# A change to a kernel

A Trainium2 kernel in raw Bass. Each change is traced through the code before it is run; then its result is given, and at the end why.

## The inputs

From the reference program:

~~~python
D_MODEL = 1024
BATCH = 1
SEQ = 128
DEPTH = 1
DEC_BATCH = 1
DEC_SEQ = 512
PAST_LEN = 256
GRID_W = 64
D_MIX = D_MODEL
D_LRU = D_MIX // 2
LRU_BLOCKS = 8
LRU_BW = D_LRU // LRU_BLOCKS
LRU_C = 8.0
CONV_W = 4
CONV_LEFT = 2
D_HGRN = D_MIX - D_LRU
HG_HEADS = 4
HG_DK = D_HGRN // HG_HEADS
HG_DV = D_HGRN // HG_HEADS
CHUNK = 16
N_EXPERTS = 16
EC_CAPACITY_FACTOR = 2
D_EXPERT = D_MODEL
N_MOD = 6
IN_SIZES = (D_LRU, D_LRU, D_HGRN, D_HGRN, D_HGRN, D_HGRN, D_HGRN)
D_IN = sum(IN_SIZES)
EPS = 1e-6
kernel_name = "hybrid_rglru_hgrn2_ec_moe_diffusion_step"
_drawn_inputs = setup_inputs
def setup_inputs(seed: int = 0) -> dict:
    key = jax.random.key(seed)
    ks = jax.random.split(key, 32)
    f32 = jnp.float32
    nrm = lambda k, shape, s: jax.random.normal(k, shape, f32) * s
    u = jax.random.uniform(ks[14], (DEPTH, 2, D_LRU), f32, minval=0.9, maxval=0.999)
    a0 = u ** (1.0 / LRU_C)
    return {
        "x_prompt": nrm(ks[0], (BATCH, SEQ, D_MODEL), 1.0),
        "x_sample": nrm(ks[1], (DEC_BATCH, DEC_SEQ, D_MODEL), 1.0),
        "state_lru": nrm(ks[2], (DEC_BATCH, DEPTH, 2, D_LRU), 0.5),
        "state_hgrn": nrm(ks[3], (DEC_BATCH, DEPTH, 2, HG_HEADS, HG_DK, HG_DV), 0.5),
        "c": nrm(ks[4], (DEC_BATCH, D_MODEL), 1.0),
        "c_ctx": nrm(ks[5], (D_MODEL,), 1.0),
        "w_ada": nrm(ks[6], (DEPTH, D_MODEL, N_MOD * D_MODEL), 0.5 * D_MODEL ** -0.5),
        "b_ada": nrm(ks[7], (DEPTH, N_MOD * D_MODEL), 0.01),
        "norm_mix": 1.0 + nrm(ks[8], (DEPTH, D_MODEL), 0.02),
        "w_in": nrm(ks[9], (DEPTH, D_MODEL, D_IN), D_MODEL ** -0.5),
        "conv_w": nrm(ks[10], (DEPTH, CONV_W, D_LRU), CONV_W ** -0.5),
        "conv_b": nrm(ks[11], (DEPTH, D_LRU), 0.01),
        "lru_wa": nrm(ks[12], (DEPTH, 2, LRU_BLOCKS, LRU_BW, LRU_BW), LRU_BW ** -0.5),
        "lru_ba": nrm(ks[13], (DEPTH, 2, D_LRU), 0.01),
        "lru_wx": nrm(ks[15], (DEPTH, 2, LRU_BLOCKS, LRU_BW, LRU_BW), LRU_BW ** -0.5),
        "lru_bx": nrm(ks[16], (DEPTH, 2, D_LRU), 0.01),
        "lru_lambda": jnp.log(a0) - jnp.log1p(-a0),
        "norm_lru": 1.0 + nrm(ks[17], (DEPTH, D_LRU), 0.02),
        "hgrn_gamma": nrm(ks[18], (2, DEPTH + 1, D_HGRN), 0.5),
        "norm_hgrn": 1.0 + nrm(ks[19], (DEPTH, HG_DV), 0.02),
        "w_out": nrm(ks[20], (DEPTH, D_MIX, D_MODEL), D_MIX ** -0.5),
        "norm_ffn": 1.0 + nrm(ks[21], (DEPTH, D_MODEL), 0.02),
        "w_router": nrm(ks[22], (DEPTH, D_MODEL, N_EXPERTS), D_MODEL ** -0.5),
        "w_gate": nrm(ks[23], (DEPTH, N_EXPERTS, D_MODEL, D_EXPERT), D_MODEL ** -0.5),
        "w_up": nrm(ks[24], (DEPTH, N_EXPERTS, D_MODEL, D_EXPERT), D_MODEL ** -0.5),
        "w_down": nrm(ks[25], (DEPTH, N_EXPERTS, D_EXPERT, D_MODEL), D_EXPERT ** -0.5),
        "norm_final": 1.0 + nrm(ks[26], (D_MODEL,), 0.02),
    }
def setup_inputs(seed=0):
    import zlib
    import numpy as np
    out = dict(_drawn_inputs(seed))
    spreads = {}
    factors = {'state_lru': 4.627,
     'state_hgrn': 8.0,
     'norm_mix': 3.513,
     'lru_ba': 8.0,
     'lru_bx': 8.0,
     'norm_lru': 8.0,
     'norm_hgrn': 8.0,
     'norm_ffn': 7.726,
     'norm_final': 2.785}
    for name, (base, spread) in spreads.items():
        noise = np.random.default_rng([zlib.crc32(name.encode()), seed]).standard_normal(out[name].shape)
        drawn = base * np.exp(spread * noise) if base else spread * noise
        out[name] = __import__('jax').numpy.asarray(drawn.astype(out[name].dtype))
    for name, factor in factors.items():
        out[name] = (out[name] * factor).astype(out[name].dtype)
    return out
~~~

## The kernel

This version passes the check below. Parts that the changes do not touch are left out, as marked.

~~~python
import numpy as np
import concourse.bass as bass
from concourse import mybir
from contextlib import ExitStack
F32 = mybir.dt.float32
I32 = mybir.dt.int32
U32 = mybir.dt.uint32
ALU = mybir.AluOpType
ACT = mybir.ActivationFunctionType
AX = mybir.AxisListType
P = 128
D = 1024
KT = D // P
TS, TP = 512, 128
T = TS + TP
NT = T // P
# ... lines 17 to 19 left out
LT = 4
# ... lines 21 to 26 left out
EPS = 1e-6
SLOTS = 6
# ... lines 29 to 35 left out
AT_ONCE = ("c", "c_ctx", "norm_mix", "norm_ffn")
# ... lines 37 to 39 left out
    ROW0[_name] = _at
    _at += _rows
# ... lines 42 to 48 stand in the diff
for _what, _slot in LOADS:
    SLOT_OF[_what] = (_slot, TURNS[_slot])
    TURNS[_slot] += 1
# ... lines 52 to 59 stand in the diff
FILL += [[(IN_GR, 0), (IN_GR, 1)], [(IN_GR, 2), (IN_GR, 3)]]
HEAD0 = [(IN_Q, 0), (IN_OG, 0), (IN_FF, 0), (IN_FB, 0), (IN_V, 0)]
EARLY = FILL[1].pop(0)
USE = {item: n for n, item in enumerate(HEAD0 + [EARLY] + [item for fill in FILL for item in fill])}
# ... lines 64 to 67 left out
def program(nc, x_prompt, x_sample, state_lru, state_hgrn, c, c_ctx, w_ada, b_ada, norm_mix, w_in,
# ... lines 69 to 75 left out
    with ctx:
# ... lines 77 to 79 left out
        def sem(name):
            return ctx.enter_context(nc.semaphore(name))
        ring = sb("ring", [P, SLOTS, KT, 512])
# ... lines 83 to 90 left out
        ident = sb("ident", [P, P])
# ... lines 92 to 94 left out
        bv = sb("bv", [P, N_MODT])
        mods = sb("mods", [P, N_MODT, 2])
        mix_scale = sb("mix_scale", [P, KT, 2])
# ... lines 98 to 107 left out
        ada_sb = sb("ada_sb", [P, 2 * P])
        eps = sb("eps", [P, 1])
# ... lines 110 to 119 left out
        stat = sb("stat", [P, 4, NT])
# ... lines 121 to 131 left out
        p45, p67 = ps("p45"), ps("p67")
        hT = reg_a[:, :].rearrange("p (k t) -> p k t", k=KT)
        acc = reg_a[:, :].rearrange("p (i d) -> p i d", i=NT)
        yT = reg_b[:, :].rearrange("p (k t) -> p k t", k=KT)
        x_tok = reg_c[:, 0:NT * D].rearrange("p (i d) -> p i d", i=NT)
# ... lines 137 to 180 left out
        which = reg_d[:, 2 * D:2 * D + T]
# ... lines 182 to 204 left out
        hid_s = reg_b[:, 1280:1280 + D]
        hid_p = reg_b[:, 2304:2304 + 512]
        hsT = reg_b[:, 2816:2816 + D].rearrange("p (k n) -> p k n", k=KT)
        hpT = reg_b[:, 3840:3840 + 512].rearrange("p (m q) -> p m q", m=4)
        xg_s = reg_c[:, 0:D]
        xg_p = reg_c[0:32, D:2 * D]
# ... lines 211 to 216 stand in the diff
            if n < 2:
# ... lines 218 to 224 stand in the diff
            return p45[:, a:a + P]
        s_late, pe_late, x_norm_a = sem("late_params_loaded"), sem("late_param_columns"), sem("x_normed_by_act")
        s_par, s_wbd, s_consts = sem("params_loaded"), sem("gate_weights_loaded"), sem("consts_made")
        s_x = [sem(f"x_loaded{i}") for i in range(NT)]
        s_zero, pads_zero = sem("gate_weights_zeroed"), sem("conv_padding_zeroed")
        loaded = [sem(f"ring_loaded{s}") for s in range(SLOTS)]
        freed = [sem(f"ring_freed{s}") for s in range(SLOTS)]
        pe_cols, pv_done = sem("param_columns"), sem("param_columns_copied")
        cs_done = sem("cond_silu")
        ada_zero, adr_ps, adr_done = sem("mod_sums_zeroed"), sem("mod_rows_in_psum"), sem("mod_rows_copied")
        ada_ps, ada_add, mods_done = sem("mods_turned"), sem("mods_added"), sem("mods_done")
        rows_ps, rows_cp, rows_st = sem("mod_rows_turned"), sem("mod_rows_ready"), sem("mod_rows_stored")
# ... lines 237 to 243 stand in the diff
        gate_ps, gate_in = sem("gate_sums"), sem("gates_sigmoid")
        gates_done, a_done = sem("lru_gates"), sem("lru_decay")
# ... lines 246 to 289 left out
        def cols(name, a=0, b=None):
            n = ROWS_OF[name] if b is None else b
            return pv[:, ROW0[name] + a:ROW0[name] + n]
# ... lines 293 to 304 stand in the diff
                return [(slice(0, T), ap[:, 0:T])]
            return [(slice(0, TS), ap[:, 0:TS][:, ::-1]), (slice(TS, T), ap[:, TS:T][:, ::-1])]
        block = ctx.enter_context(nc.Block())
        @block.sync
        def _(sp_eng):
# ... lines 310 to 316 stand in the diff
                    sp_eng.wait_ge(freed[s], turn)
                src = {"ada": w_ada_v, "in": w_in_v, "out": w_out_v}[kind][:, :, i * 512:(i + 1) * 512]
                sp_eng.dma_start(ring[:, s], src).then_inc(loaded[s], 16)
            with sp_eng.Fori(0, PAIRS) as i:
                for m, kh, e in PAIR_LOADS:
                    s, turn = chunk(m, kh, e)
                    sp_eng.wait_ge(freed[s], i * 2 + turn)
                    wsrc = {"g": w_gate, "u": w_up, "d": w_down}[m][0]
                    src = wsrc[bass.ds(i * 2 + e, 1), kh * 512:(kh + 1) * 512, :]
                    sp_eng.dma_start(wide[:, s], src.rearrange("o (p k) n -> p (o k) n", p=P)).then_inc(loaded[s], 16)
            for e in range(2):
                for kind in range(2):
                    sp_eng.wait_ge(added[e][kind], 16 * (PAIRS - 1))
            for i in range(NT):
                sp_eng.dma_start(acc[:, i, :], sum_rows[i * P:(i + 1) * P, :]).then_inc(back, 16)
            for i in range(NT):
                sp_eng.wait_ge(f_y, i + 1)
                dst = y_sample[0, i * P:(i + 1) * P, :] if i < NT - 1 else y_prompt[0]
                sp_eng.dma_start(dst, acc[:, i, :]).then_inc(y_dma, 16)
            sp_eng.wait_ge(y_dma, NT * 16)
        @block.gpsimd
        def _(pool):
            nc.gpsimd.memset(eps[:, :], EPS).then_inc(s_consts, 1)
            nc.gpsimd.memset(ident[:, :], 0.0).then_inc(pool_step, 1)
            nc.gpsimd.memset(ones[:, :], 1.0).then_inc(s_consts, 1)
            pool.wait_ge(pool_step, 1)
            nc.gpsimd.affine_select(out=ident[:, :], in_=ident[:, :], compare_op=ALU.not_equal, fill=1.0, base=0,
                                    pattern=[[-1, P]], channel_multiplier=1).then_inc(s_consts, 1)
            nc.gpsimd.memset(causal[:, :], 1).then_inc(pool_step, 1)
            pool.wait_ge(pool_step, 2)
            nc.gpsimd.affine_select(out=causal[:, :], in_=causal[:, :], compare_op=ALU.is_ge, fill=0.0, base=0,
                                    pattern=[[1, P]], channel_multiplier=-1).then_inc(s_consts, 1)
            nc.gpsimd.memset(reg_e[:, :], 0.0).then_inc(s_zero, 1)
            pool.wait_ge(s_zero, 1)
            for name, r in ROWS_OF.items():
# ... lines 352 to 358 stand in the diff
                        src = w[0, d].rearrange("(j h) p e -> h p j e", h=2)[hf]
                        at = 64 * (hf ^ g)
                        pool.dma_start(wbd[at:at + 64, g, d, :, 64 * hf:64 * hf + 64], src).then_inc(s_wbd, 16)
# ... lines 362 to 370 stand in the diff
                if u == 0:
                    pool.wait_ge(lru_y, 1)
# ... lines 373 to 393 left out
            def rows_out(i):
# ... lines 395 to 397 left out
                nc.gpsimd.tensor_tensor(in_fours(h_tok[i % 2]), fours(acc[:, i, :]),
                                        stat[:, 3, i:i + 1].unsqueeze(2).unsqueeze(3).to_broadcast([P, 2, 4, P]), ALU.mult).then_inc(pool_step, 1)
# ... lines 400 to 404 left out
            pool.wait_ge(gr_y, LT)
# ... lines 406 to 420 left out
            for half in range(2):
                pool.sem_inc(freed[SLOT_OF[("out", half)][0]], 1)
# ... lines 423 to 426 left out
            for i in range(PAIRS - 1):
# ... lines 428 to 432 left out
                pool.indirect_dma_start(sum_rows, bass.IndirectOffsetOnAxis(row_s[0:CS, i:i + 1], 0), out_s[0:CS, :], None,
                                        compute_op=ALU.add).then_inc(added[0][0], 16)
                pool.wait_ge(added[0][0], 16 * (i + 1))
                pool.indirect_dma_start(sum_rows, bass.IndirectOffsetOnAxis(row_b[:, i:i + 1], 0), out_s[CS:2 * CS, :], None,
                                        compute_op=ALU.add).then_inc(added[1][0], 16)
                pool.wait_ge(out_done, 3 * i + 6)
                pool.indirect_dma_start(sum_rows, bass.IndirectOffsetOnAxis(row_p[0:CP, i:i + 1], 0), out_p[0:CP, :], None,
                                        compute_op=ALU.add).then_inc(added[0][1], 16)
                pool.wait_ge(added[0][1], 16 * (i + 1))
                pool.indirect_dma_start(sum_rows, bass.IndirectOffsetOnAxis(row_b[0:CP, 8 + i:9 + i], 0), out_p[32:32 + CP, :], None,
                                        compute_op=ALU.add).then_inc(added[1][1], 16)
# ... lines 444 to 450 left out
        def _(pe):
            def mm(out, lhsT, rhs, start=True, stop=True, **kw):
# ... lines 453 to 459 stand in the diff
                    pe.wait_ge(gate_in, 3 + n)
                else:
                    pe.wait_ge(empty[n % 2], n // 2)
            def project_sample(item, ks=range(KT)):
# ... lines 464 to 471 left out
            def project_prompt(item):
# ... lines 473 to 476 left out
                for k in range(KT):
                    r = mm(pa[n % 2][:, TS:T], ring[:, s, k, j * P:(j + 1) * P], hT[:, k, TS:T], k == 0, k == KT - 1)
                r.then_inc(full, 1)
                if j == HEADS - 1:
                    pe.wait_ge(full, n + 1)
                    pe.sem_inc(freed[s], 1)
            def project(item):
# ... lines 484 to 494 stand in the diff
                    for q in range(4):
# ... lines 496 to 536 stand in the diff
                        pe.sem_inc(freed[s], 1)
            def gates(j, d):
                n = 4 * j + 2 * d
                pe.wait_ge(conv_done, (2, 4, 7, 8)[j])
                if n == 0:
                    pe.wait_ge(s_wbd, 16 * 9)
                    pe.wait_ge(xr_in, LT)
                elif n == 2:
                    pe.wait_ge(xr_in, LT)
# ... lines 546 to 554 left out
            def lru_sum():
                pe.wait_ge(lsq_done, LT + 1)
                pe.wait_ge(gate_in, 4 * LT)
                mm(p45[:, 0:TS], ones[:, :], sq[0][:, 0:TS])
                mm(p45[:, TS:T], ones[:, :], sq[0][:, TS:T]).then_inc(ln_ps, 1)
                nc.tensor.transpose(p67[0:8, 0:P], lru_last[:, :, :].rearrange("p d j -> p (d j)"), ident[:, :]).then_inc(lst_ps, 1)
            def head_norm(h):
# ... lines 562 to 564 left out
                mm(p45[:, TS:T], ones[:, :], hn[:, TS:T]).then_inc(hn_ps, 1)
# ... lines 566 to 632 left out
            def gate_prompt(a, b):
# ... lines 634 to 640 left out
                if b == LT * KT:
                    r.then_inc(full, 1)
                    pe.wait_ge(full, N_USE + 1)
                    pe.sem_inc(freed[s], 1)
            def y_last(half, ks):
                s = SLOT_OF[("out", half)][0]
                for k in ks:
                    if k == LT and half == 0:
                        pe.wait_ge(empty[0], N_USE // 2 + 1)
                    elif k == 0:
                        pe.wait_ge(gr_y, LT + 1)
# ... lines 652 to 654 left out
            def y_sums(i, a, b):
                m = N_USE + i
                for n in range(a, b):
# ... lines 658 to 666 left out
                    if i == 0 and k < LT:
                        pe.wait_ge(gr_y, k + 1)
                    r = mm(pa[m % 2][:, half * 512:half * 512 + 512], yT[:, k, i * P:(i + 1) * P], ring[:, s, k, :],
                           at == 0, at == KT - 1)
# ... lines 671 to 703 stand in the diff
            project_sample(HEAD0[0], range(0, 4))
# ... lines 705 to 720 left out
            for u in range(UNITS):
# ... lines 722 to 727 left out
                elif u in ADA_UNIT:
                    pe.wait_ge(sc_done, NSC * u)
                if u in ADA_UNIT:
                    ada_sum(ADA_UNIT[u])
# ... lines 732 to 738 stand in the diff
                    for k in range(KT):
                        r = mm(p45[0:NE, 768:770], w_rt[:, k, :], mods[:, 3 * KT + k, :], k == 0, k == KT - 1)
# ... lines 741 to 839 left out
            mm(slots_in_s[0:CS, 16:24], idf_h[1], ident[0:NE, 1:NE:2]).then_inc(slots_ps, 1)
# ... lines 841 to 858 left out
            def add_rows(i):
# ... lines 860 to 862 left out
                for half in range(2):
                    cols = slice(512 * half, 512 * half + 512)
                    pe.wait_ge(out_done, 3 * PAIRS + (1 + half if i < 3 else 3))
                    if i < NT - 1:
                        r = mm(dst[:, cols], which[:, i * P:(i + 1) * P], out_s[:, cols])
                    else:
                        rows = slice(64 * half, 64 * half + 64)
                        r = mm(dst[:, cols], which[rows, TS:T], out_q[rows, :])
                    r.then_inc(oh_ps, 1)
            def pair(i, head, last=False):
# ... lines 873 to 879 stand in the diff
                        k = 4 * kh + k4
                        for q in range(P // SW):
                            rows = slice(q * SW, (q + 1) * SW)
                            w = wide[:, chunk(m, kh, q * SW // CS)[0], k4, cols]
                            r = mm(dst[rows, cols], xT[:, k, rows], w, k == 0, k == KT - 1)
                            if (m, kh, half, k4) == ("u", 1, 1, 3) and q % 2 == 1:
                                r.then_inc(freed[chunk(m, kh, q // 2)[0]], 1)
                    return r
                def prompt_sums(m, kh, xT, dst):
                    for k4 in range(4):
                        k = 4 * kh + k4
                        for q in range(4):
# ... lines 892 to 895 left out
                            if k4 == 3 and half == 1 and (m, kh) != ("u", 1):
                                r.then_inc(freed[s], 1)
# ... lines 898 to 991 left out
        def _(act):
            steps = [0]
            def chain(ins):
                steps[0] += 1
                ins.then_inc(act_step, 1)
                act.wait_ge(act_step, steps[0])
            def A(out, in_, f, **kw):
                return nc.scalar.activation(out, in_, f, **kw)
            for name in AT_ONCE:
                r = ROWS_OF[name]
# ... lines 1002 to 1046 stand in the diff
                    act.wait_ge(pads_zero, 1)
                if j >= 2:
# ... lines 1049 to 1052 left out
                A(xpad[j % 2][:, ns + CONV_LEFT:ns + CONV_LEFT + TP], four[j][:, TS:T], ACT.Copy).then_inc(xr_in, 1)
            for j in range(LT):
                conv_input(j)
            def lru_gates(j):
# ... lines 1057 to 1059 left out
                for d in range(2):
                    for g in range(2):
                        n = 4 * j + 2 * d + g
                        act.wait_ge(gate_ps, n + 1)
                        A((rg, ig)[g][b][d], gate_at(j, d, g)[:, 0:T], ACT.Sigmoid,
                          bias=col(("lru_ba", "lru_bx")[g], 4 * d + j)).then_inc(gate_in, 1)
                if j == 0:
                    act.wait_ge(sp_done, 1)
                for d in range(2):
                    act.wait_ge(gate_in, 4 * j + 2 * d + 1)
                    A(th[b][d], rg[b][d], ACT.Tanh, scale=sp[:, 3, 4 * d + j:4 * d + j + 1]).then_inc(gates_done, 1)
            def lru_exp(j):
                b = j % 2
                act.wait_ge(gates_done, 2 * j + 2)
                for d in range(2):
                    A(rg[b][d], rg[b][d], ACT.Exp, scale=sp[:, 4, 4 * d + j:4 * d + j + 1]).then_inc(a_done, 1)
            def lru_root(j):
                for d in range(2):
                    act.wait_ge(z_done, 2 * j + d + 1)
                    A(th[j % 2][d], th[j % 2][d], ACT.Sqrt).then_inc(sqrt_done, 1)
# ... lines 1080 to 1083 left out
            def projected(item):
# ... lines 1085 to 1087 left out
                src, e = pa[n % 2][:, 0:T], empty[n % 2]
# ... lines 1089 to 1194 left out
            def rows_in(count):
                act.wait_ge(xs_ps, count + 1)
                for k in range(KT // 2, KT):
                    r = A(xsT[:, k, :], p67[:, k * P:(k + 1) * P], ACT.Identity, bias=x_mod[:, 1, 0, k:k + 1],
                          scale=x_mod[:, 0, 0, k:k + 1])
                r.then_inc(xs_done, 1)
            for i in range(NT):
# ... lines 1202 to 1225 left out
                if i == NT - 2:
                    act.wait_ge(full, N_USE + 1)
                    A(gate_p, pa[0][:, 0:LT * P], ACT.Gelu_apprx_tanh).then_inc(empty[0], 1)
            def hidden(i):
# ... lines 1230 to 1233 left out
                s, turn = chunk("g", 1, 1)
                act.wait_ge(freed[s], i * 2 + turn + 1)
                A(in_fours(hid_p), fours(p45[:, 0:512]), ACT.Silu).then_inc(silu_done, 1)
                turned = ((hsT[:, 0:4, :].rearrange("p k n -> p (k n)"), pa[0][:, 0:512]),
                          (hpT.rearrange("p m q -> p (m q)"), pa[0][:, 512:1024]),
                          (hsT[:, 4:8, :].rearrange("p k n -> p (k n)"), p45[:, 0:512]))
                for n, (dst, src) in enumerate(turned):
                    act.wait_ge(ht2_ps, i * 3 + n + 1)
                    A(dst, src, ACT.Copy).then_inc(ht2_done, 1)
# ... lines 1243 to 1247 left out
            for i in range(NT):
# ... lines 1249 to 1251 left out
                A(h_tok[i % 2], acc[:, i, :], ACT.Square, accum_out=stat[:, 0, i:i + 1]).then_inc(f_ss, 1)
                act.wait_ge(f_ss, i + 1)
                A(stat[:, 2, i:i + 1], stat[:, 0, i:i + 1], ACT.Sqrt, bias=eps[:, 0:1], scale=1.0 / D).then_inc(f_std, 1)
        @block.vector
        def _(dve):
            steps = [0]
            def chain(ins):
                steps[0] += 1
                ins.then_inc(dve_step, 1)
                dve.wait_ge(dve_step, steps[0])
            V = nc.vector
# ... lines 1263 to 1312 stand in the diff
            gam = cols("hgrn_gamma").rearrange("p (d l h) -> p d l h", d=2, l=2)
            V.tensor_tensor(dgam[:, :].rearrange("p (d h) -> p d h", d=2), gam[:, :, 0, :], gam[:, :, 1, :],
# ... lines 1315 to 1323 left out
            for n in range(15, 0, -2):
                chain(V.tensor_tensor(acc8, acc8, w2, ALU.mult))
                chain(V.tensor_scalar(acc8, acc8, 1.0 / n, None, ALU.add))
            chain(V.tensor_tensor(acc8, acc8, w, ALU.mult))
            chain(V.tensor_scalar(acc8, acc8, 2.0, None, ALU.mult))
            chain(V.tensor_scalar(sp[:, 5, :], sp[:, 5, :], 0.0, None, ALU.max))
# ... lines 1330 to 1344 stand in the diff
                src_s = xpad[j % 2][:, 0:ns].rearrange("p (r w) -> p r w", r=ROWS)
                src_p = xpad[j % 2][:, ns:XP]
                dst_s = xc[j][:, 0:TS].rearrange("p (r w) -> p r w", r=ROWS)
                dst_p = xc[j][:, TS:T]
# ... lines 1349 to 1374 left out
            def lru_in(j):
                b = j % 2
                if j == 0:
                    dve.wait_ge(conv_done, LT + 2)
# ... lines 1379 to 1440 left out
            for u in range(UNITS):
# ... lines 1442 to 1492 left out
                V.tensor_copy(state_out[:, :], p67[:, 3 * P:4 * P]).then_inc(s_done, 1)
                if u == 5:
                    dve.wait_ge(ada_add, 12)
                    for n, j in ((0, 2), (1, 5)):
                        V.tensor_copy(row_cols[:, n, :, :].rearrange("p g k -> p k g"), mods[:, j * KT:(j + 1) * KT, :])
                    chain(V.tensor_scalar(ffn_scale[:, :, :], mods[:, 4 * KT:5 * KT, :], 1.0, None, ALU.add))
                    chain(V.tensor_tensor(ffn_scale[:, :, :], ffn_scale[:, :, :], cols("norm_ffn").unsqueeze(2).to_broadcast([P, KT, 2]),
                                          ALU.mult))
# ... lines 1501 to 1507 stand in the diff
                    V.tensor_tensor(stack[:, :], stack[:, :], ident[:, 96:96 + NE], ALU.add)
                    V.memset(w_rs[:, :, :, NE:32], 0.0)
                    for g in range(2):
                        r = V.tensor_tensor(w_rs[:, g, :, 0:NE], w_rt[:, :, :], ffn_scale[:, :, g:g + 1].to_broadcast([P, KT, NE]), ALU.mult)
# ... lines 1512 to 1516 left out
                V.copy_predicated(scT[:, 2 * P:T].rearrange("p (n t) -> p n t", n=3), causal3,
                                  p67[:, 640:1024].rearrange("p (n t) -> p n t", n=3)).then_inc(sc_done, 1)
# ... lines 1519 to 1522 left out
                if d == 0:
                    V.tensor_copy(o_sum[:, :], p67[:, 0:T]).then_inc(o_done, 1)
                else:
                    dve.wait_ge(o_done, u)
                    V.tensor_tensor(o_sum[:, 0:TS], o_sum[:, 0:TS], p67[:, 0:TS][:, ::-1], ALU.add)
                    V.tensor_tensor(o_sum[:, TS:T], o_sum[:, TS:T], p67[:, TS:T][:, ::-1], ALU.add).then_inc(o_done, 1)
# ... lines 1529 to 1531 left out
            def residual(i, half):
# ... lines 1533 to 1539 left out
                V.tensor_tensor(acc[:, i, cols_], acc[:, i, cols_], y_tmp[:, cols_], ALU.add).then_inc(acc_done, 1)
# ... lines 1541 to 1568 left out
            def turned(i):
# ... lines 1570 to 1660 left out
            def hidden(i):
# ... lines 1662 to 1664 left out
                for half in range(2):
                    if half == 0:
                        dve.wait_ge(u_ps2, i * 2 + 2)
                    else:
                        s, turn = chunk("u", 1, 1)
# ... lines 1670 to 1675 left out
            with dve.Fori(0, PAIRS - 1) as i:
# ... lines 1677 to 1686 left out
                s, turn = chunk("d", 1, 1)
# ... lines 1688 to 1720 left out
            def add_rows(i):
                src = (pa[0], p67, pa[1], p45, pa[0])[i]
# ... lines 1723 to 1733 left out
            def prompt_out():
                s, turn = chunk("d", 1, 1)
# ... lines 1736 to 1769 left out
~~~

## The check

Each version is built for the chip and then run in the instruction-level simulator with its race detector on. The run must end, and the outputs must be finite and agree with the reference within bounds. A version can fail by a data race, a semaphore race, a deadlock, NaN or inf, wrong values, a read of memory that it has not written, or a refusal by the build. The simulator fills memory that was never written with NaN and refuses most reads of bytes that still belong to an earlier tile.

## Change 1, to the kernel above

~~~diff
--- before.py
+++ after.py
@@ -42,7 +42,7 @@
 N_PARAM = _at
 N_MODT = 6 * KT
 IN_XR, IN_GR, IN_Q, IN_FF, IN_FB, IN_V, IN_OG = range(7)
-LOADS = [(("ada", 0), 0), (("ada", 2), 1), (("in", IN_XR), 4), (("ada", 1), 2), (("ada", 3), 3),
+LOADS = [(("ada", 0), 0), (("in", IN_XR), 4), (("ada", 1), 1), (("ada", 2), 2), (("ada", 3), 3),
          (("in", IN_Q), 5), (("in", IN_OG), 0), (("in", IN_FF), 1), (("in", IN_FB), 2), (("in", IN_V), 3)]
 LOADS += [(("ada", c), 4) for c in range(4, 12)] + [(("in", IN_GR), 4), (("out", 0), 5), (("out", 1), 0)]
 SLOT_OF, TURNS = {}, [0] * SLOTS
@@ -52,8 +52,7 @@
 PAIR_LOADS = [(m, kh, e) for m in "gud" for kh in range(2) for e in range(2)]
 FIRST_SLOT = 1
 SW = 32
-ADA = [0, 2, 1, 3] + list(range(4, 12))
-X_ORDER = [4, 5, 6, 7, 0, 1, 2, 3]
+MIXED = 4
 FILL = []
 for _h in range(1, HEADS):
     FILL += [[(IN_Q, _h), (IN_OG, _h)], [(IN_FF, _h), (IN_FB, _h), (IN_V, _h)]]
@@ -211,6 +210,11 @@
         out_s = reg_c[:, 2 * D:3 * D]
         out_p = reg_c[:, 3 * D:4 * D]
         four = [pa[0], pa[1], p45, p67]
+        def ada_round(at):
+            return at + 1 if at < MIXED else MIXED + (at - MIXED) // 2 + 1
+        def x_at(i, late):
+            n = i if not late else (i - 1) % 6
+            return four[n // 2][:, 512 * (n % 2):512 * (n % 2) + 512]
         def gate_at(j, d, g):
             return four[g if (j, d) == (0, 1) else 2 + g]
         def score_at(n):
@@ -218,7 +222,7 @@
                 return p45[:, 512 * n:512 * n + P]
             return p67[:, 640 + P * (n - 2):640 + P * (n - 1)]
         def ada_at(at, turned):
-            if at < 4:
+            if at < MIXED:
                 a = 512 + 256 * turned + P * (at % 2)
                 return p67[:, a:a + P]
             a = P + 512 * turned + P * (at % 2)
@@ -237,7 +241,7 @@
         act_step, dve_step, pool_step = sem("act_step"), sem("dve_step"), sem("pool_step")
         x_norm = sem("x_normed")
         rstd_x, ss_x = sem("x_rstd"), sem("x_squares")
-        xt_ps, xt_act, xt_dve, h_late = sem("x_turned"), sem("hT_by_act"), sem("hT_by_dve"), sem("hT_late_half")
+        xt_ps, xt_act, xt_dve, h_mod = sem("x_turned"), sem("hT_by_act"), sem("hT_by_dve"), sem("hT_modulated")
         full = sem("pa_full")
         empty = [sem("pa0_empty"), sem("pa1_empty")]
         xr_ps, xr_in, conv_done = sem("xr_sums"), sem("conv_input"), sem("conv_done")
@@ -293,12 +297,15 @@
         def flat(ap):
             names = "abcdef"[:len(ap.shape)]
             return ap.rearrange(f"{' '.join(names)} -> ({' '.join(names)})") if len(names) > 1 else ap
+        def loaded_by(s, turn):
+            return 16 * (turn + 1 + (s < SLOTS - 1))
         def chunk(m, kh, e):
             n = PAIR_LOADS.index((m, kh, e))
             s = (FIRST_SLOT + n) % SLOTS
             return s, TURNS[s] + n // SLOTS
         w_in_v = w_in[0].rearrange("(k p) n -> p k n", p=P)
         w_ada_v = w_ada[0].rearrange("(k p) n -> p k n", p=P)
+        w_mix_v = w_ada[0].rearrange("(k p) (g c n) -> p k g c n", p=P, c=MIXED, n=2 * P)
         w_out_v = w_out[0].rearrange("(k p) n -> p k n", p=P)
         def seq(ap, d):
             if d == 0:
@@ -310,7 +317,20 @@
             for i in range(NT):
                 src = x_sample[0, i * P:(i + 1) * P, :] if i < NT - 1 else x_prompt[0]
                 sp_eng.dma_start(x_tok[:, i, :], src).then_inc(s_x[i], 16)
-            for what, s in LOADS:
+            def mixed(c):
+                s = SLOT_OF[("ada", c)][0]
+                for g in range(2):
+                    sp_eng.dma_start(ring[:, s, :, 2 * P * g:2 * P * g + 2 * P], w_mix_v[:, :, g, c, :]).then_inc(loaded[s], 16)
+            def first_columns(a, b):
+                s = SLOT_OF[("in", IN_XR)][0]
+                sp_eng.dma_start(ring[:, s, a:b, :], w_in_v[:, a:b, IN_XR * 512:(IN_XR + 1) * 512]).then_inc(loaded[s], 16)
+            mixed(0)
+            first_columns(0, 2)
+            mixed(1)
+            first_columns(2, KT)
+            mixed(2)
+            mixed(3)
+            for what, s in LOADS[1 + MIXED:]:
                 kind, i = what
                 turn = SLOT_OF[what][1]
                 if turn:
@@ -352,7 +372,7 @@
                 if name not in AT_ONCE:
                     at = ROW0[name] - N_ONCE
                     pool.dma_start(lrow[at:at + r, :], flat(params[name]).rearrange("(r q) -> r q", q=P)).then_inc(s_late, 16)
-            pool.wait_ge(loaded[SLOT_OF[("in", IN_XR)][0]], 16)
+            pool.wait_ge(loaded[SLOT_OF[("ada", 2)][0]], loaded_by(SLOT_OF[("ada", 2)][0], 0))
             for g, w in enumerate((lru_wa, lru_wx)):
                 for d in range(2):
                     for hf in range(2):
@@ -362,9 +382,8 @@
             pool.dma_start(w_rt[:, :, :], w_router[0].rearrange("(k p) n -> p k n", p=P)).then_inc(s_wbd, 16)
             pool.wait_ge(lst_done, 1)
             pool.dma_start(flat(new_state_lru).rearrange("(r q) -> r q", q=P), lru_last_r[:, :]).then_inc(st_dma, 16)
-            pool.wait_ge(xt_act, 4)
-            pool.wait_ge(xt_dve, 4)
-            pool.wait_ge(h_late, 1)
+            pool.wait_ge(h_mod, MIXED)
+            pool.wait_ge(xt_dve, NT + MIXED)
             nc.gpsimd.tensor_copy(hT_p[:, :, :], hT[:, :, TS:T]).then_inc(pool_step, 1)
             for u in range(2 * HEADS):
                 h, d = u // 2, u % 2
@@ -453,7 +472,7 @@
                 return nc.tensor.matmul(out, lhsT, rhs, start=start, stop=stop, **kw)
             def wait_load(what):
                 s, turn = SLOT_OF[what]
-                pe.wait_ge(loaded[s], 16 * (turn + 1))
+                pe.wait_ge(loaded[s], loaded_by(s, turn))
                 return s
             def wait_pa(n):
                 if n < 2:
@@ -484,11 +503,11 @@
                 project_sample(item)
                 project_prompt(item)
             def ada_sum(at):
-                s = wait_load(("ada", ADA[at]))
+                s = wait_load(("ada", at))
                 if at == 0:
                     pe.wait_ge(ada_zero, 1)
                     pe.wait_ge(cs_done, 2)
-                elif at % 2 == 0:
+                elif at < MIXED or at % 2 == 0:
                     pe.wait_ge(ada_add, at)
                 dst = ada_at(at, 0)
                 for k in range(KT):
@@ -496,41 +515,41 @@
                         r = mm(dst[32 * q:32 * q + 2, :], cs[:, k, :], ring[:, s, k, q * P:(q + 1) * P], k == 0, k == KT - 1)
                 r.then_inc(freed[s], 1)
             def ada_turn(at):
-                pe.wait_ge(adr_done, at // 2 + 1)
+                pe.wait_ge(adr_done, ada_round(at))
+                if at < MIXED:
+                    nc.tensor.transpose(ada_at(at, 1), ada_sb[:, (at % 2) * P:(at % 2 + 1) * P], ident[:, :]).then_inc(ada_ps, 1)
+                    return
                 for n in range(2):
                     r = nc.tensor.transpose(ada_at(at + n, 1), ada_sb[:, n * P:(n + 1) * P], ident[:, :])
                 r.then_inc(ada_ps, 1)
-            def x_turn(a, b):
-                for n in range(a, b):
-                    k, buf = X_ORDER[n], four[n % 3]
-                    if n >= 3:
-                        pe.wait_ge((xt_act, xt_dve)[(n - 3) % 2], (n - 3) // 2 + 1)
-                    for i in range(NT):
-                        if n == 0:
-                            pe.wait_ge(x_norm if i < 3 else x_norm_a, i % 3 + 1)
-                        r = nc.tensor.transpose(buf[:, i * P:(i + 1) * P], x_tok[:, i, k * P:(k + 1) * P], ident[:, :])
-                    r.then_inc(xt_ps, 1)
-            def xr_sample(j, late):
-                s = wait_load(("in", IN_XR))
-                if late:
-                    pe.wait_ge(h_late, 1)
-                elif j == 2:
-                    pe.wait_ge(xt_dve, 3)
-                elif j < 2:
-                    pe.wait_ge((xt_act, xt_dve)[j], 4)
-                for k in range(4 * late, 4 * late + 4):
-                    if not late and j == 2:
-                        pe.wait_ge((xt_act, xt_dve)[k % 2], 3 + k // 2)
+            def x_turn(i, late):
+                if not late:
+                    pe.wait_ge(x_norm, i + 1)
+                elif i >= 1:
+                    pe.wait_ge(xt_dve, i)
+                for m in range(4):
+                    k = 4 * late + m
+                    r = nc.tensor.transpose(x_at(i, late)[:, m * P:(m + 1) * P], x_tok[:, i, k * P:(k + 1) * P], ident[:, :])
+                r.then_inc(xt_ps, 1)
+            def xr_sample(j, m):
+                s = SLOT_OF[("in", IN_XR)][0]
+                pe.wait_ge(loaded[s], 16 * (1 + (m > 0)))
+                pe.wait_ge(h_mod, m + 1)
+                if m == 0:
+                    pe.wait_ge(xt_act, NT)
+                    pe.wait_ge(xt_dve, NT)
+                if j == LT - 1:
+                    pe.wait_ge(pv_done, 2)
+                for k in (2 * m, 2 * m + 1):
                     mm(four[j][:, 0:TS], ring[:, s, k, j * P:(j + 1) * P], hT[:, k, 0:TS], k == 0, k == KT - 1)
-            def xr_prompt(j, late):
+            def xr_prompt(j, ks):
                 s = SLOT_OF[("in", IN_XR)][0]
-                ks = range(4 * late, 4 * late + 4)
                 if j == LT - 1:
-                    pe.wait_ge(ada_add, 4)
-                    ks = range(KT)
+                    pe.wait_ge(ada_add, MIXED)
+                pe.wait_ge(xt_dve, NT + ks[-1] // 2 + 1)
                 for k in ks:
                     r = mm(four[j][:, TS:T], ring[:, s, k, j * P:(j + 1) * P], hT[:, k, TS:T], k == 0, k == KT - 1)
-                if late:
+                if ks[-1] == KT - 1:
                     r.then_inc(xr_ps, 1)
                     if j == LT - 1:
                         pe.wait_ge(xr_ps, LT)
@@ -671,33 +690,49 @@
                     if at == KT - 1:
                         r.then_inc(y_ps, 1)
             pe.wait_ge(s_consts, 3)
+            x_turn(0, 0)
+            x_turn(1, 0)
             pe.wait_ge(s_par, 16 * (len(AT_ONCE) + 1))
             nc.tensor.transpose(p67[:, 0:N_ONCE], prow[0:N_ONCE, 0:P], ident[0:N_ONCE, 0:N_ONCE])
             nc.tensor.transpose(p67[:, P:P + N_MODT], prow[0:N_MODT, P:2 * P], ident[0:N_MODT, 0:N_MODT]).then_inc(pe_cols, 1)
-            x_turn(0, 3)
+            x_turn(2, 0)
+            x_turn(0, 1)
+            x_turn(3, 0)
+            x_turn(1, 1)
+            x_turn(4, 0)
             ada_sum(0)
+            x_turn(2, 1)
+            ada_turn(0)
+            x_turn(3, 1)
+            x_turn(4, 1)
             pe.wait_ge(pv_done, 1)
             pe.wait_ge(s_late, 16 * (len(ROWS_OF) - len(AT_ONCE)))
             nl = N_PARAM - N_ONCE
             nc.tensor.transpose(p67[:, N_ONCE:N_PARAM], lrow[0:nl, :], ident[0:nl, 0:nl]).then_inc(pe_late, 1)
+            for j in range(3):
+                xr_sample(j, 0)
             ada_sum(1)
-            x_turn(3, 5)
-            ada_turn(0)
-            x_turn(5, 8)
-            xr_sample(2, 0)
-            xr_prompt(2, 0)
-            pe.wait_ge(pv_done, 2)
             xr_sample(3, 0)
+            ada_turn(1)
+            for j in range(3):
+                xr_prompt(j, (0, 1))
+            xr_sample(0, 1)
+            xr_sample(1, 1)
             ada_sum(2)
-            xr_sample(0, 0)
+            xr_sample(2, 1)
+            ada_turn(2)
+            xr_sample(3, 1)
+            for j in range(3):
+                xr_prompt(j, (2, 3))
             ada_sum(3)
-            xr_prompt(0, 0)
-            ada_turn(2)
-            xr_sample(1, 0)
-            xr_prompt(1, 0)
-            for j in range(LT):
-                xr_sample(j, 1)
-                xr_prompt(j, 1)
+            xr_sample(0, 2)
+            ada_turn(3)
+            xr_sample(0, 3)
+            xr_prompt(0, range(4, KT))
+            for j in range(1, LT):
+                xr_sample(j, 2)
+                xr_sample(j, 3)
+                xr_prompt(j, range(4, KT) if j < LT - 1 else range(KT))
             gates(0, 0)
             gates(0, 1)
             gates(1, 0)
@@ -732,7 +767,7 @@
                 project_prompt(fill[0])
                 turn_v(u)
                 if u == 6:
-                    pe.wait_ge(mods_done, 3)
+                    pe.wait_ge(mods_done, 5)
                     pe.wait_ge(hlog, u // 2)
                     nc.tensor.transpose(p45[0:64, 896:1024], row_cols[:, :, :, :].rearrange("p n g k -> p (n g k)"),
                                         ident[:, :]).then_inc(rows_ps, 1)
@@ -873,7 +908,7 @@
                 def use(m, kh):
                     for e in range(2):
                         s, turn = chunk(m, kh, e)
-                        pe.wait_ge(loaded[s], i * 32 + 16 * (turn + 1))
+                        pe.wait_ge(loaded[s], i * 32 + loaded_by(s, turn))
                 def sample_sums(m, kh, half, xT, dst, steps=(0, 1, 2, 3)):
                     cols = slice(half * 512, half * 512 + 512)
                     for k4 in steps:
@@ -1002,45 +1037,47 @@
                 act.dma_start(prow[ROW0[name]:ROW0[name] + r, 0:P],
                               flat(params[name]).rearrange("(r q) -> r q", q=P)).then_inc(s_par, 16)
             act.dma_start(prow[0:N_MODT, P:2 * P], b_ada[0].rearrange("(r q) -> r q", q=P)).then_inc(s_par, 16)
+            act.wait_ge(s_consts, 1)
+            A(stat[:, 2, 0:1], eps[:, 0:1], ACT.Sqrt).then_inc(rstd_x, 1)
             for i in range(NT):
                 act.wait_ge(s_x[i], 16)
                 A(yT_rows[:, i, :], x_tok[:, i, :], ACT.Square, accum_out=stat[:, 0, i:i + 1]).then_inc(ss_x, 1)
-            act.wait_ge(rstd_x, 1)
-            A(stat[:, 2, :], stat[:, 1, :], ACT.Sqrt).then_inc(rstd_x, 1)
-            act.wait_ge(rstd_x, 3)
-            for i in range(3, NT):
-                A(x_tok[:, i, :], x_tok[:, i, :], ACT.Identity, scale=stat[:, 3, i:i + 1]).then_inc(x_norm_a, 1)
+                act.wait_ge(ss_x, i + 1)
+                if i == 0:
+                    act.wait_ge(rstd_x, 1)
+                A(stat[:, 2, i:i + 1], stat[:, 0, i:i + 1], ACT.Sqrt, bias=eps[:, 0:1], scale=1.0 / D).then_inc(rstd_x, 1)
             act.wait_ge(pv_done, 1)
             A(cs[:, :, 0], cols("c"), ACT.Silu).then_inc(cs_done, 1)
             A(cs[:, :, 1], cols("c_ctx"), ACT.Silu).then_inc(cs_done, 1)
             def ada_copy(at):
+                if at < MIXED:
+                    s, turn = SLOT_OF[("ada", at)]
+                    act.wait_ge(freed[s], turn + 1)
+                    if at >= 2:
+                        act.wait_ge(ada_ps, at - 1)
+                    A(ada_sb[:, (at % 2) * P:(at % 2 + 1) * P], ada_at(at, 0), ACT.Copy).then_inc(adr_done, 1)
+                    return
                 for n in range(2):
-                    s, turn = SLOT_OF[("ada", ADA[at + n])]
+                    s, turn = SLOT_OF[("ada", at + n)]
                     act.wait_ge(freed[s], turn + 1)
-                if at >= 2:
-                    act.wait_ge(ada_ps, at // 2)
-                src = p67[:, 512:768] if at < 4 else p45[:, P:3 * P]
-                A(ada_sb[:, :], src, ACT.Copy).then_inc(adr_done, 1)
-            def x_copy(n):
-                k, buf = X_ORDER[n], four[n % 3]
-                act.wait_ge(xt_ps, n + 1)
-                if n < 4:
-                    A(hT[:, k, :], buf[:, 0:T], ACT.Copy).then_inc(xt_act, 1)
-                else:
-                    A(hT[:, k, 0:TS], buf[:, 0:TS], ACT.Identity, bias=mods[:, k, 0:1], scale=mix_scale[:, k, 0:1])
-                    A(hT[:, k, TS:T], buf[:, TS:T], ACT.Identity, bias=mods[:, k, 1:2],
-                      scale=mix_scale[:, k, 1:2]).then_inc(xt_act, 1)
-            x_copy(0)
-            x_copy(2)
+                act.wait_ge(ada_ps, ada_round(at) - 1)
+                A(ada_sb[:, :], p45[:, P:3 * P], ACT.Copy).then_inc(adr_done, 1)
+            def x_copy(i, turned):
+                act.wait_ge(xt_ps, turned)
+                A(hT[:, 4:KT, i * P:(i + 1) * P], x_at(i, 1).rearrange("p (k t) -> p k t", k=4), ACT.Copy).then_inc(xt_act, 1)
+            x_copy(0, 4)
+            x_copy(1, 6)
             ada_copy(0)
-            act.wait_ge(mods_done, 1)
-            x_copy(4)
-            x_copy(6)
+            x_copy(2, 8)
+            x_copy(3, 9)
+            x_copy(4, 10)
+            ada_copy(1)
             act.wait_ge(sp_e, 1)
             A(sp[:, 1, :], sp[:, 0, :], ACT.Exp, scale=-1.0).then_inc(sp_e, 1)
             A(lb[:, :], dgam[:, :], ACT.Sigmoid).then_inc(sp_e, 1)
             A(oml[:, :], dgam[:, :], ACT.Sigmoid, scale=-1.0).then_inc(sp_e, 1)
             ada_copy(2)
+            ada_copy(3)
             def conv_input(j):
                 act.wait_ge(xr_ps, j + 1)
                 if j == 0:
@@ -1263,50 +1300,63 @@
             V.memset(p67[:, 512:768], 0.0).then_inc(ada_zero, 1)
             V.memset(xpad[0], 0.0)
             V.memset(xpad[1], 0.0).then_inc(pads_zero, 1)
+            def x_copy(i, turned):
+                dve.wait_ge(xt_ps, turned)
+                V.tensor_copy(hT[:, 0:4, i * P:(i + 1) * P], x_at(i, 0).rearrange("p (k t) -> p k t", k=4)).then_inc(xt_dve, 1)
+            def x_rows(i):
+                dve.wait_ge(rstd_x, i + 2)
+                chain(V.reciprocal(stat[:, 3, i:i + 1], stat[:, 2, i:i + 1]))
+                V.tensor_scalar(x_tok[:, i, :], x_tok[:, i, :], stat[:, 3, i:i + 1], None, ALU.mult).then_inc(x_norm, 1)
+            x_rows(0)
+            x_rows(1)
+            x_copy(0, 1)
+            x_rows(2)
+            x_copy(1, 2)
             dve.wait_ge(pe_cols, 1)
             chain(V.tensor_copy(pv[:, 0:N_ONCE], p67[:, 0:N_ONCE]))
             V.tensor_copy(bv[:, :], p67[:, P:P + N_MODT]).then_inc(pv_done, 1)
-            dve.wait_ge(ss_x, NT)
-            chain(V.tensor_scalar(stat[:, 1, :], stat[:, 0, :], 1.0 / D, EPS, ALU.mult, ALU.add))
-            V.tensor_scalar(stat[:, 1, :], stat[:, 1, :], 1.0, None, ALU.mult).then_inc(rstd_x, 1)
-            dve.wait_ge(rstd_x, 2)
-            V.reciprocal(stat[:, 3, :], stat[:, 2, :]).then_inc(rstd_x, 1)
-            dve.wait_ge(rstd_x, 3)
-            for i in range(3):
-                V.tensor_scalar(x_tok[:, i, :], x_tok[:, i, :], stat[:, 3, i:i + 1], None, ALU.mult).then_inc(x_norm, 1)
-            def modulate(k, src):
-                for g, (a, b) in enumerate(((0, TS), (TS, T))):
-                    r = V.tensor_scalar(hT[:, k, a:b], src[:, a:b], mix_scale[:, k, g:g + 1], mods[:, k, g:g + 1], ALU.mult, ALU.add)
-                return r
-            def x_copy(n):
-                k, buf = X_ORDER[n], four[n % 3]
-                dve.wait_ge(xt_ps, n + 1)
-                if n < 4:
-                    V.tensor_copy(hT[:, k, :], buf[:, 0:T]).then_inc(xt_dve, 1)
-                else:
-                    modulate(k, buf).then_inc(xt_dve, 1)
+            x_rows(3)
+            x_copy(2, 3)
+            x_rows(4)
+            x_copy(3, 5)
+            x_copy(4, 7)
             def ada_bias(at):
-                dve.wait_ge(ada_ps, at // 2 + 1)
+                dve.wait_ge(ada_ps, ada_round(at))
+                if at < MIXED:
+                    for g in range(2):
+                        c = KT * g + 2 * at
+                        r = V.tensor_tensor(mods[:, c:c + 2, :], ada_at(at, 1).rearrange("p (m x) -> p m x", x=32)[:, 2 * g:2 * g + 2, 0:2],
+                                            bv[:, c:c + 2].unsqueeze(2).to_broadcast([P, 2, 2]), ALU.add)
+                    r.then_inc(ada_add, 1)
+                    return
                 for n in range(2):
-                    c = ADA[at + n]
+                    c = at + n
                     V.tensor_tensor(mods[:, 4 * c:4 * c + 4, :], ada_at(at + n, 1).rearrange("p (m x) -> p m x", x=32)[:, :, 0:2],
                                     bv[:, 4 * c:4 * c + 4].unsqueeze(2).to_broadcast([P, 4, 2]), ALU.add).then_inc(ada_add, 1)
-            def scale_cols(half):
-                a, b = 4 * half, 4 * half + 4
+            def mod_cols(at):
+                a, b = 2 * at, 2 * at + 2
+                ada_bias(at)
+                dve.wait_ge(ada_add, at + 1)
                 chain(V.tensor_scalar(mix_scale[:, a:b, :], mods[:, KT + a:KT + b, :], 1.0, None, ALU.add))
                 V.tensor_tensor(mix_scale[:, a:b, :], mix_scale[:, a:b, :],
-                                cols("norm_mix", a, b).unsqueeze(2).to_broadcast([P, 4, 2]), ALU.mult).then_inc(mods_done, 1)
-            x_copy(1)
-            x_copy(3)
-            ada_bias(0)
-            dve.wait_ge(ada_add, 2)
-            scale_cols(0)
-            dve.wait_ge(mods_done, 1)
-            x_copy(5)
-            x_copy(7)
+                                cols("norm_mix", a, b).unsqueeze(2).to_broadcast([P, 2, 2]), ALU.mult).then_inc(mods_done, 1)
+                dve.wait_ge(mods_done, at + 1)
+            def modulate(at, g):
+                t0, t1 = ((0, TS), (TS, T))[g]
+                for k in (2 * at, 2 * at + 1):
+                    r = V.tensor_scalar(hT[:, k, t0:t1], hT[:, k, t0:t1], mix_scale[:, k, g:g + 1], mods[:, k, g:g + 1],
+                                        ALU.mult, ALU.add)
+                r.then_inc((h_mod, xt_dve)[g], 1)
+            mod_cols(0)
+            dve.wait_ge(xt_dve, NT)
+            modulate(0, 0)
+            modulate(0, 1)
             dve.wait_ge(pe_late, 1)
             V.tensor_copy(pv[:, N_ONCE:N_PARAM], p67[:, N_ONCE:N_PARAM]).then_inc(pv_done, 1)
             dve.wait_ge(pv_done, 2)
+            mod_cols(1)
+            modulate(1, 0)
+            modulate(1, 1)
             lam = cols("lru_lambda")
             chain(V.tensor_scalar(sp[:, 5, :], lam, -1.0, None, ALU.mult))
             chain(V.tensor_tensor(sp[:, 0, :], sp[:, 5, :], lam, ALU.max))
@@ -1330,15 +1380,12 @@
             chain(V.tensor_tensor(acc8, acc8, sp[:, 5, :], ALU.add))
             chain(V.tensor_scalar(sp[:, 4, :], acc8, -8.0, None, ALU.mult))
             V.tensor_scalar(sp[:, 3, :], acc8, 8.0, None, ALU.mult).then_inc(sp_done, 1)
-            ada_bias(2)
-            dve.wait_ge(ada_add, 4)
-            scale_cols(1)
-            dve.wait_ge(mods_done, 2)
-            dve.wait_ge(xt_act, 2)
-            dve.wait_ge(xt_dve, 2)
-            for k in range(4, KT):
-                r = modulate(k, hT[:, k, :])
-            r.then_inc(h_late, 1)
+            for at in (2, 3):
+                mod_cols(at)
+                if at == 2:
+                    dve.wait_ge(xt_act, NT)
+                modulate(at, 0)
+                modulate(at, 1)
             def conv(j):
                 dve.wait_ge(xr_in, j + 1)
                 ns = ROWS * (GRID_W + 3)
@@ -1501,7 +1548,7 @@
                     V.tensor_copy(row_cols[:, 2, :, :].rearrange("p g k -> p k g"), ffn_scale[:, :, :])
                     V.tensor_copy(row_cols[:, 3, :, :].rearrange("p g k -> p k g"),
                                   mods[:, 3 * KT:4 * KT, :]).then_inc(mods_done, 1)
-                    dve.wait_ge(mods_done, 3)
+                    dve.wait_ge(mods_done, 5)
                     dve.wait_ge(s_wbd, 16 * 9)
                     chain(V.tensor_tensor(stack[:, :], ident[:, 0:NE], ident[:, 32:32 + NE], ALU.add))
                     chain(V.tensor_tensor(stack[:, :], stack[:, :], ident[:, 64:64 + NE], ALU.add))
~~~

### Trace

1. The diff, hunk by hunk.
   - `LOADS`: XR goes second (slot 4); ada 0..3 take slots 0..3. `ADA` and `X_ORDER` go; `MIXED = 4`.
   - New `ada_round` and `x_at` (half-tile PSUM banks of `four`); `ada_at` uses `MIXED`.
   - `h_late` becomes `h_mod`; new `loaded_by` and `w_mix_v`.
   - SP: `mixed(c)` is two DMAs per ada chunk; `first_columns` is two DMAs for XR, on `loaded[4]`.
   - Pool: waits on ada 2's load, and on `h_mod` and `xt_dve`.
   - PE: `ada_sum`, `ada_turn`, `x_turn`, `xr_sample`, `xr_prompt` and the head schedule.
   - ACT: root per tile, copies of the late half, four `ada_copy`. DVE: `x_rows`, copies, `mod_cols`, `modulate`.
   - `mods_done` threshold 3 becomes 5; `use` adopts `loaded_by`.

2. Load counts. Slots 0..3 receive two DMAs on turn 0 (32), slot 4 two for XR (32), slot 5 one for Q (16). `loaded_by(s, turn)` is `16 * (turn + 1 + (s < 5))`: 32 for (0,0), 48 for (0,1), 16 for (5,0). The pair loop adds two loads per slot per trip, `i * 32`. `LOADS[1 + MIXED:]` skips exactly the five loads issued by hand. `freed` still rises once per chunk, so `freed[s] >= turn` keeps its meaning. Closed.

3. Mixed columns. `"(k p) (g c n)"` with c=4, n=256 gives 6144 = 6*4*256. Chunk c holds shift columns 1024*0+256c and scale columns 1024+256c. Thus q=0,1 are shift tiles 2c, 2c+1 and q=2,3 the scale tiles. `ada_bias` writes `mods[:, KT * g + 2 * at ...]` from m = 2g, 2g+1, which matches. Each DMA has three dims with a contiguous last run. Values are right.

4. XR load. SP issues `first_columns(0, 2)`, `mixed(1)`, `first_columns(2, KT)` with no wait between, and both XR pieces end in `.then_inc(loaded[s], 16)` on the same `loaded[4]`. PE's reader is `pe.wait_ge(loaded[s], 16 * (1 + (m > 0)))`, so 16 for m=0. Question: can that 16 be made up from both DMAs? The Trainium skill's DMA page says a DMA's 16 comes as single increments from engines that finish independently, and that two in flight on one semaphore can let a wait for the first pass early. Same-queue issue does not order completion.
   With 15 engines of the first piece landed and one of the second, the value is 16 while part of `ring[:, 4, 0:2, :]` is not there.
   Is something else ordering it? Before the matmuls of `xr_sample(0, 0)` PE has waited, besides `loaded[4]`, for `s_consts`, `s_par`, `x_norm`, `ada_zero`, `loaded[0] >= 32`, `cs_done`, `adr_done`, `xt_dve`, `pv_done`, `s_late`, and then `h_mod >= 1` and `xt_act`. None depends on the first XR piece. `ada_sum(1)` comes after `xr_sample(0..2, 0)` and concerns slot 1. Nothing on SP holds back the second piece. The suspicion stands: different increments can meet the wait. For m >= 1 the wait is 32, the full total, and is sound.

5. Statistics. ACT's first `rstd_x` increment comes from the Sqrt of `eps` after `s_consts >= 1`; Pool's first consts increment is the `eps` memset, and `ones` follows in the same queue. Tile i then brings `rstd_x` to i+2, after `ss_x >= i+1`; tile 0 also waits for the earlier write to `stat[:, 2, 0:1]`. DVE `x_rows(i)` waits `rstd_x >= i + 2`, chains the reciprocal, and scales in place after the Square has read. Closed.

6. Turn buffers. Early tiles 0..4 use pa0 low, pa0 high, pa1 low, pa1 high, p45 low. Late tile 0 has n = (-1) % 6 = 5: p45 high, unused before. Late 1..4 use n = 0..3 and wait `xt_dve >= i`, the DVE copy out of that very bank. PE's `xt_ps` order is (0,0)=1, (1,0)=2, (2,0)=3, (0,1)=4, (3,0)=5, (1,1)=6, (4,0)=7, (2,1)=8, (3,1)=9, (4,1)=10. DVE waits 1,2,3,5,7 and ACT 4,6,8,9,10. These agree, and no bank is used by two engines at once.

7. p67. Param transposes use the low bank, ada the high one. `ada_sum(0)` waits `ada_zero`; `ada_sum(1..3)` wait `ada_add >= at`, so DVE has left the bank. ACT's copy waits `freed[s]`, and each turn waits `adr_done >= at + 1`. `xr_sample(3, 0)` waits `pv_done >= 2`, after DVE's last read of the low bank. `xr_prompt(3, ...)` waits `ada_add >= 4` and runs all eight k in one group. For j<3 the prompt group occupies the high bank alone, and the k lists (0,1), (2,3), 4..7 cover it with one start. Closed.

8. `ada_sb` halves: copy 2 waits `ada_ps >= 1`, copy 3 waits 2, copy 4 waits `ada_round(4) - 1` = 4. Rounds for at=4,6,8,10 are 5..8. `ada_add` ends at 4+8 = 12, as `u == 5` expects. `mods_done` is 4+1 = 5. Closed.

9. Modulation in place. k 0..3 were written by DVE (`xt_dve >= NT`), k 4..7 by ACT (`xt_act >= NT` before at=2). `h_mod` reaches m+1 after the sample part, `xt_dve` NT+m+1 after the prompt part; `xr_prompt` waits `NT + ks[-1] // 2 + 1`: 6, 7, 9. Pool waits 4 and 9. All match.

10. Deadlock walk. x_turn(3,0) needs `x_norm` 4: `x_rows(3)` follows `pe_cols`, which PE has already given. x_turn(4,0) needs 5, after `x_copy(2, 3)`. `ada_turn(0)` needs ACT's copy after `xt_ps` 6, already issued. `xr_sample(3, 0)` needs `pe_late`, issued before. `ada_turn(2)` needs ACT past `sp_e`, which DVE reaches after `modulate(1, 1)` with no PE demand beyond turn 1. `xr_sample(0, 2)` needs turn 2, `xr_sample(0, 3)` turn 3; both precede. No cycle.

11. Left-out lines, among them any other uses of `mods_done` and where `prow` lies, cannot be judged.

12. Weighing. Counts, banks, values and waits close everywhere except step 4. There two DMAs in flight share `loaded[4]`, and a wait for 16 is meant to name only the first. The wait can be met by increments of either, whatever the data timing. The forecast is a semaphore race at `xr_sample(0, 0)`; the doubt is whether the detector treats DMAs of one queue as ordered.

Verdict before the run: it fails with a semaphore race (chance of passing: 36 in 100).

### Result

The version failed with a semaphore race.

~~~text
SemaphoreRace: PE (I-593) waits for semaphore $117 ring_loaded4 >= 16, which can be met by SP (I-59) (incremented it to 16) and also by SP (I-62) (incremented it to 32): on hardware the wait may pass after either.
~~~

## Trying a fix

Step 4 found it: PE (I-593) waits for `ring_loaded4` >= 16 meaning the first XR piece, likely SP (I-59), yet the second, likely SP (I-62), increments the same semaphore. The first piece needs its own semaphore; a wait on SP would delay the loads behind it.

~~~diff
--- before.py
+++ after.py
@@ -244,4 +244,5 @@
         xt_ps, xt_act, xt_dve, h_mod = sem("x_turned"), sem("hT_by_act"), sem("hT_by_dve"), sem("hT_modulated")
         full = sem("pa_full")
+        xr_first = sem("first_columns_loaded")
         empty = [sem("pa0_empty"), sem("pa1_empty")]
         xr_ps, xr_in, conv_done = sem("xr_sums"), sem("conv_input"), sem("conv_done")
@@ -299,5 +300,5 @@
             return ap.rearrange(f"{' '.join(names)} -> ({' '.join(names)})") if len(names) > 1 else ap
         def loaded_by(s, turn):
-            return 16 * (turn + 1 + (s < SLOTS - 1))
+            return 16 * (turn + 1 + (s < MIXED))
         def chunk(m, kh, e):
             n = PAIR_LOADS.index((m, kh, e))
@@ -324,5 +325,5 @@
             def first_columns(a, b):
                 s = SLOT_OF[("in", IN_XR)][0]
-                sp_eng.dma_start(ring[:, s, a:b, :], w_in_v[:, a:b, IN_XR * 512:(IN_XR + 1) * 512]).then_inc(loaded[s], 16)
+                sp_eng.dma_start(ring[:, s, a:b, :], w_in_v[:, a:b, IN_XR * 512:(IN_XR + 1) * 512]).then_inc(loaded[s] if a else xr_first, 16)
             mixed(0)
             first_columns(0, 2)
@@ -534,5 +535,5 @@
             def xr_sample(j, m):
                 s = SLOT_OF[("in", IN_XR)][0]
-                pe.wait_ge(loaded[s], 16 * (1 + (m > 0)))
+                pe.wait_ge(loaded[s] if m else xr_first, 16)
                 pe.wait_ge(h_mod, m + 1)
                 if m == 0:
~~~

Each XR wait now names one DMA: `xr_first` for k 0 and 1, `loaded[4]` for the rest. Slot 4 loses one load of 16, so `loaded_by` gives the extra 16 only to slots 0 to 3; ada 4 then waits for 32 and the pair loads follow the same count. The risks are a left-out wait on `loaded[4]` with a fixed count, the extra semaphore, and a second fault behind this one. A pass is the likelier outcome. Chance of passing: 80 in 100.

The patched version passed the check.

The run confirms that the first-piece wait and the new slot counts pass together; the patched version was not run on a chip. The patch cures the fault: `xr_first` is raised by one DMA, so 16 means that piece has landed. It adds no wait on SP and gives up one more semaphore, while both XR pieces can still be in flight together. The two DMAs of `mixed` need no mending, since their readers wait for the full 32.

## Why change 1 failed

For a wait for at least a count of DMA increments, an increment it does not count is safe only when ordered after the wait or after the increments it does count. The second piece's increments were ordered after neither. The rule agrees with the DMA page of the Trainium skill, so a chip can be harmed: the matmuls may read `ring[:, 4, 0:2, :]` too early. Before the change one XR DMA raised that semaphore to 16, and slot 4's next load waited for `freed`.

The trace in hindsight. Step 4 decided it, before the run and from the printed lines alone. The result settles the doubt of step 12: being issued on one queue does not order two DMAs for such a wait. Step 2 checked only the full totals, which hold; the partial count came up in step 4. The pass of the patched version fits the closing of steps 5 to 10 in the simulator. Step 11 left unprinted lines unjudged; the fault did not rest on them.

To carry over. When two DMAs raise one semaphore, as after a change that splits one load, check whether any wait names a partial count of it while both can be in flight. A wait for the total of both is sound where every further increment is ordered after that wait or after the increments it counts. A wait for the first piece alone is sound with its own semaphore, or with a second DMA that is ordered after that wait or after the first piece's increments.
